# A change to a kernel

A Trainium2 kernel in raw Bass for eight cores. Each change is traced through the code before it is run; then its result is given, and at the end why.

## The inputs

From the reference program:

~~~python
D_MODEL = 2048
BATCH = 4
SEQ = 4096
DEPTH = 1
CONV_WIDTH = D_MODEL // 2
CONV_KERNEL = 31
ATTN_WIDTH = D_MODEL - CONV_WIDTH
N_HEADS = 16
HEAD_DIM = ATTN_WIDTH // N_HEADS
MIX_WIDTH = CONV_WIDTH + ATTN_WIDTH
DILATED_PATTERNS = ((128, 1), (512, 4), (2048, 16))
SPLITS = (CONV_WIDTH, CONV_WIDTH, CONV_WIDTH, ATTN_WIDTH, ATTN_WIDTH, ATTN_WIDTH, ATTN_WIDTH)
IN_WIDTH = sum(SPLITS)
SPLIT_POINTS = tuple(int(i) for i in np.cumsum(SPLITS)[:-1])
RMS_EPS = 1e-6
LN_EPS = 1e-5
MASK_VALUE = -1e30
def setup_inputs(seed: int = 0) -> dict:
    key = jax.random.key(seed)
    ks = jax.random.split(key, 13)
    f32 = jnp.float32
    nrm = lambda k, shape, scale: jax.random.normal(k, shape, f32) * scale
    return {
        "x": nrm(ks[0], (BATCH, SEQ, D_MODEL), 1.0),
        "norm_g": 1.0 + nrm(ks[1], (DEPTH, D_MODEL), 0.02),
        "w_in": nrm(ks[2], (DEPTH, D_MODEL, IN_WIDTH), D_MODEL ** -0.5),
        "conv_w": nrm(ks[3], (DEPTH, CONV_KERNEL, CONV_WIDTH), CONV_KERNEL ** -0.5),
        "conv_b": nrm(ks[4], (DEPTH, CONV_WIDTH), 0.01),
        "conv_norm_g": 1.0 + nrm(ks[5], (DEPTH, CONV_WIDTH), 0.02),
        "conv_norm_b": nrm(ks[6], (DEPTH, CONV_WIDTH), 0.01),
        "conv_pw_w": nrm(ks[7], (DEPTH, CONV_WIDTH, CONV_WIDTH), CONV_WIDTH ** -0.5),
        "conv_pw_b": nrm(ks[8], (DEPTH, CONV_WIDTH), 0.01),
        "q_norm_g": 1.0 + nrm(ks[9], (DEPTH, HEAD_DIM), 0.02),
        "k_norm_g": 1.0 + nrm(ks[10], (DEPTH, HEAD_DIM), 0.02),
        "w_out": nrm(ks[11], (DEPTH, MIX_WIDTH, D_MODEL), MIX_WIDTH ** -0.5),
    }
~~~

## The kernel

This version passes the check below. Parts that the changes do not touch are left out, as marked.

~~~python
import numpy as np
import ml_dtypes
from contextlib import ExitStack
import concourse.bass as bass
import concourse.mybir as mybir
from concourse.bass_utils import run_bass_kernel_spmd
F32 = mybir.dt.float32
BF16 = mybir.dt.bfloat16
ALU = mybir.AluOpType
AF = mybir.ActivationFunctionType
D = 2048
S = 4096
NB = 4
TPC = 2048
TB = 1024
IN_W = 7168
COL = dict(val=0, glu=1024, gate=2048, q=3072, k=4096, v=5120, bg=6144)
RMS_EPS = 1e-6
# ... lines 19 to 25 stand in the diff
def in_time(ap):
    return ap.rearrange("p (r j) -> p j r", r=16)
def by_time(ap):
    return ap.rearrange("p (j r) -> p r j", r=16)
def sl(start, count, step=1):
    return slice(start, start + (count - 1) * step + 1, step)
class Signal:
# ... lines 33 to 35 left out
    def tick(self, *key):
        self.n += self.step
        self.values[key] = self.n
        return self.sem, self.step
    def at(self, *key):
        return self.sem, self.known.get(key, 1)
    def now(self):
        return self.sem, self.n
# ... lines 44 to 46 left out
    def make(self, name, step=1):
        s = Signal(self.es.enter_context(self.nc.semaphore(name)), step, self.known.get(name, {}))
        self.all[name] = s
        return s
    def table(self):
        return {n: s.values for n, s in self.all.items()}
class Psum:
# ... lines 54 to 56 left out
        self.before, self.place, self.known = [None] * 8, {}, known
        self.uses = [0] * 12
    def take(self, key, unit):
        banks = (unit,) if unit < 8 else (2 * unit - 16, 2 * unit - 15)
        held = {self.before[b] for b in banks if self.before[b]}
        self.uses[unit] += 1
        self.place[key] = (unit, self.uses[unit])
        for b in banks:
            self.before[b] = self.place[key]
        return [(self.free_sem[u], n) for u, n in sorted(held)]
# ... lines 67 to 70 left out
    def freed(self, key):
        return self.free_sem[self.unit(key)], 1
    def full(self, key):
        unit, n = self.known.get(key, (8, 1))
        return self.full_sem[unit], n
    def done(self, key):
        unit, n = self.known.get(key, (8, 1))
        return self.free_sem[unit], n
# ... lines 79 to 81 left out
    def at(self, name, shape, dt, off):
        self.n += 1
        size = int(np.prod(shape[1:])) * (2 if dt == BF16 else 4)
        end = off + (size + 31) // 32 * 32
        assert end <= SB_END, (name, end)
        return self.nc.alloc_sbuf_tensor_at(f"{name}_{self.n}", list(shape), dt, offset=off), end
def build_once(known, known_units):
    nc = bass.Bass("TRN2", target_bir_lowering=False)
    dt_in = lambda name, shape, dt=F32: nc.dram_tensor(name, list(shape), dt, kind="ExternalInput").ap()
# ... lines 91 to 98 stand in the diff
    flag_d = dt_in("flag", [128, 1])
# ... lines 100 to 110 stand in the diff
    P = Psum(sg, known_units)
    mem = Mem(nc)
    pos = SB_BASE
    def keep(name, shape, dt):
        nonlocal pos
        t, pos = mem.at(name, shape, dt, pos)
        return t
    hTA = keep("hT", [128, 16, TB], BF16)
    wbuf, wpw = [], []
    for i in range(3):
        wpw.append(mem.at(f"wbufpw{i}", [128, 8, 1024], BF16, pos)[0])
        wbuf.append(keep(f"wbuf{i}", [128, 16, 512], BF16))
    hTB = mem.at("hTB", [128, 16, TB], BF16, pos)[0]
# ... lines 124 to 138 stand in the diff
    wkv = wbuf + [wkv3]
    masks = mem.at("masks", [128, 4, 1024], BF16, SB_END - 8192)[0]
    def region(specs, start):
        out, p = {}, start
        for name, count, shape, dt in specs:
            ts = []
            for i in range(count):
                t, p = mem.at(name + (str(i) if count > 1 else ""), shape, dt, p)
                ts.append(t)
            out[name] = ts if count > 1 else ts[0]
        return out, p
    NORM_SPEC = [("xt", 3, [128, D], F32), ("xn", 2, [128, D], BF16), ("gbt", 1, [128, D], F32), ("ss", 2, [128, 1], F32),
                 ("rs", 2, [128, 1], F32)]
    KV_SPEC = [("vnat", 1, [128, 8, 8, 2, 66], BF16), ("ksq", 2, [128, TB], BF16), ("kln", 2, [128, TB], F32),
               ("kTo", 2, [128, TB], BF16)]
# ... lines 154 to 167 stand in the diff
    atb2, pa = region([("vt", 2, [128, NVT, 132], BF16), ("pt", 6, [128, 1024], BF16), ("acc", 4, [128, TB], F32),
                       ("sgb", 2, [128, TB], BF16), ("kTw", 2, [128, 3 * TB], BF16)], pq)
    atb.update(atb2)
    otb, _ = region([("xr", 3, [128, 512], F32), ("ot", 2, [128, 512], F32)], SB_END - 8192 - 10240)
# ... lines 172 to 175 left out
    def bank(b):
        return PP[b // 2][:, (b % 2) * 512:(b % 2) * 512 + 512]
    def bank_bf(b):
        return PPb[b // 2][:, (b % 2) * 1024:(b % 2) * 1024 + 1024].rearrange("p (c t) -> p c t", c=8)
    def pair(key):
        return PP[P.unit(key) - 8]
    consts_in = sg.make("consts_in", 16)
    vec05_made = sg.make("vec05_made")
# ... lines 184 to 196 left out
    v_stored = sg.make("v_stored", 16)
# ... lines 198 to 210 stand in the diff
    var_made = sg.make("var_made")
    rstd_ln = sg.make("rstd_ln")
    rstd_made = sg.make("rstd_made")
    y_centred = sg.make("y_centred")
# ... lines 215 to 220 stand in the diff
    vt_in = [sg.make(f"vt_in{i}", 16) for i in range(2)]
# ... lines 222 to 234 left out
    ot_out = [sg.make(f"ot_out{i}", 16) for i in range(2)]
# ... lines 236 to 242 left out
    def weight(stage, blk, kind, i=0):
# ... lines 244 to 260 left out
    def norm_act(e):
        for it in range(34):
# ... lines 263 to 272 left out
            if it < 32:
# ... lines 274 to 280 left out
                e.activation(out=nb["rs"][i][:], in_=nb["ss"][i][:], func=AF.Ln, bias=RMS_EPS,
                             scale=1.0 / D).then_inc(*s0_ln.tick(it))
# ... lines 283 to 327 left out
        blk = ORDER[i]
# ... lines 329 to 346 left out
        def proj(hp, half):
            key = ("k", blk, hp)
            if half == 0:
                if i == 0 and hp % 4 == 0:
                    e.wait_ge(*kv_w_in[2 + hp // 4].at())
                for s in P.take(key, 8 + hp % 2):
                    e.wait_ge(*s)
            for c in range(16):
                m = e.matmul(pair(key)[:, half * 512:half * 512 + 512], lhsT=wkv[2 + hp // 4][:, c, (hp % 4) * 128:(hp % 4) * 128 + 128],
                             rhs=H[:, c, half * 512:half * 512 + 512], start=(c == 0), stop=(c == 15))
            if half == 1:
                m.then_inc(*P.filled(key))
        proj(0, 0)
        proj(0, 1)
        for hp in range(8):
# ... lines 362 to 374 left out
    def kv_act(e, i, bg):
        blk = ORDER[i]
# ... lines 377 to 390 left out
        for hp in range(8):
# ... lines 392 to 402 left out
            e.activation(out=kvb["kln"][j][:].rearrange("p (j r) -> p j r", r=16), in_=in_time(pair(kn)[:]), func=AF.Ln,
                         bias=RMS_EPS, scale=1.0 / 64).then_inc(*P.freed(kn))
            e.wait_ge(*P.done(kn))
            e.activation(out=kvb["kln"][j][:], in_=kvb["kln"][j][:], func=AF.Exp, scale=-0.5).then_inc(*kexp_made.tick(blk, hp))
    def kv_dve(e, i, bg):
        blk = ORDER[i]
        vnat = kvb["vnat"]
        ones_v = vnat[:].rearrange("p t g h e -> p (t g h) e")[:, :, 64:66]
        if i == 0:
            e.memset(ones_v, 1.0).then_inc(*ones_set.tick(0, 0))
            e.wait_ge(*ones_set.now())
            e.tensor_scalar(out=ones_v, in0=ones_v, scalar1=flag[:, 0:1], scalar2=None, op0=ALU.mult).then_inc(*ones_set.tick(0))
            for _ in range(3):
                next(bg)
        for tt in range(8):
# ... lines 418 to 423 left out
            e.wait_ge(*P.full(key))
            e.tensor_copy(out=vnat[:, tt, 4:8, :, 0:64],
                          in_=bank(P.unit(key)).rearrange("p (g h e) -> p g h e", h=2, e=64)).then_inc(*P.freed(key))
        for hp in range(8):
# ... lines 428 to 432 left out
            elif i:
                e.wait_ge(*k_stored[j].at(ORDER[i - 1], hp + 6))
            e.scalar_tensor_tensor(out=kvb["kTo"][j][:].rearrange("p (j r) -> p j r", r=16), in0=in_time(pair(key)[:]),
# ... lines 436 to 443 stand in the diff
            for _ in range(2):
                next(bg, None)
        for tt in range(8):
            norm_steps(bg, i, tt)
            if i == 2:
                for half in range(2):
                    e.wait_ge(*P.done(("tr", 23, half)))
                e.dma_start(out=h_s[:, 2 * tt:2 * tt + 2], in_=hTB[:, 2 * tt:2 * tt + 2]
                            ).then_inc(*(h_stored.tick() if tt == 7 else h_stored.tick(tt)))
        for cb in range(2):
            e.wait_ge(*P.done(("v", blk, cb, 7)))
            e.wait_ge(*P.done(("v", blk, cb, 6)))
            e.wait_ge(*P.done(("v", blk, cb, 5)))
# ... lines 457 to 460 left out
        for hp in range(8):
            norm_steps(bg, i, 8 + hp)
# ... lines 463 to 468 stand in the diff
                wb, w_ok, n = weight("conv", blk, kind, c // 4)
                e.wait_ge(*w_ok)
                key = (kind, blk, c)
                for s in P.take(key, u):
                    e.wait_ge(*s)
                for half in range(2):
                    for ck in range(16):
                        m = e.matmul(pair(key)[:, half * 512:half * 512 + 512], lhsT=wb[:, ck, (c % 4) * 128:(c % 4) * 128 + 128],
                                     rhs=hTA[:, ck, half * 512:half * 512 + 512], start=(ck == 0), stop=(ck == 15))
                m.then_inc(*P.filled(key))
                w_last[n] = key
        def halo(wi):
            for kind, name, b in (("hv", "val", 4), ("hg", "glu", 5)):
                wb, w_ok, n = weight("conv", blk, name, wi)
                e.wait_ge(*w_ok)
                key = (kind, wi)
                for s in P.take(key, b):
                    e.wait_ge(*s)
                for j in range(4):
                    for ck in range(16):
# ... lines 489 to 535 stand in the diff
                    m = e.matmul(pair(key)[:, half * 512:half * 512 + 512], lhsT=wb[:, ck, (c % 4) * 128:(c % 4) * 128 + 128],
# ... lines 537 to 553 stand in the diff
        if blk == 2:
            e.wait_ge(*v_stored.at(2))
            e.wait_ge(*k_stored[0].at(2, 6))
# ... lines 557 to 705 stand in the diff
            key = ("q", blk, hp)
            if half == 0:
                e.wait_ge(*w_ok)
                for s in P.take(key, 8 + hp % 2):
                    e.wait_ge(*s)
            for c in range(16):
                m = e.matmul(pair(key)[:, half * 512:half * 512 + 512], lhsT=wb[:, c, (hp % 4) * 128:(hp % 4) * 128 + 128],
                             rhs=hTA[:, c, half * 512:half * 512 + 512], start=(c == 0), stop=(c == 15))
# ... lines 714 to 723 stand in the diff
                e.wait_ge(*s)
            e.wait_ge(*qsq_made.at(blk, hp))
            for half in range(2):
# ... lines 727 to 733 stand in the diff
        for hp in range(8):
            key, qn, i = ("q", blk, hp), ("qn", blk, hp), hp % 2
            e.wait_ge(*P.full(key))
            if hp >= 2:
                e.wait_ge(*P.full(("qn", blk, hp - 2)))
            e.activation(out=qb["qsq"][i][:], in_=pair(key)[:], func=AF.Square).then_inc(*qsq_made.tick(blk, hp))
            e.wait_ge(*P.full(qn))
            if hp >= 2:
                e.wait_ge(*P.done(("q", blk, hp - 2)))
            e.activation(out=qb["qln"][i][:], in_=pair(qn)[:], func=AF.Ln, bias=RMS_EPS, scale=1.0 / 64).then_inc(*P.freed(qn))
# ... lines 744 to 750 stand in the diff
            e.scalar_tensor_tensor(out=mixT[:, 8 + hp, :], in0=pair(key)[:], scalar=qkg[:, 0:1], in1=qb["qln"][hp % 2][:],
                                   op0=ALU.mult, op1=ALU.mult).then_inc(*P.freed(key))
# ... lines 753 to 907 left out
    def attn_sp(e, blk):
        e0 = blk * TB
        lo = e0 - 2 * TB
        def load_k(hp):
            e.dma_start(out=atb["kTw"][hp % 2][:], in_=kT_s[hp, :, lo:e0 + TB]).then_inc(*k_in[hp % 2].tick(blk, hp))
        def load_v(hp, part):
# ... lines 914 to 917 left out
            else:
# ... lines 919 to 924 left out
                e.dma_start(out=vt[:, 37:45],
                            in_=v_s[e0:e0 + TB, hp, :].rearrange("(p r) e -> p r e", r=8)).then_inc(*sig.tick(blk, hp))
        e.wait_ge(*swish_made.at(blk, 7))
# ... lines 928 to 932 left out
                e.wait_ge(*k_stored[1].at(b, 7))
# ... lines 934 to 941 stand in the diff
            i = hp % 2
            for h in range(2):
                e.wait_ge(*P.done(("o", blk, hp, h, 1)))
# ... lines 945 to 956 left out
            e.wait_ge(*den_out.now())
# ... lines 958 to 963 left out
        def tile(n, chunks):
            cb, tt = n // 8, n % 8
            wb, w_ok, wn = weight("out", blk, "out", cb)
            if tt == 0 and chunks[0] == 0:
                e.wait_ge(*w_ok)
            key, b = ("out", blk, n), n % 6
            if chunks[0] == 0:
                for s in P.take(key, b):
                    e.wait_ge(*s)
            for c in chunks:
                m = e.matmul(bank(b), lhsT=mixT[:, c, tt * 128:(tt + 1) * 128], rhs=wb[:, c, :], start=(c == 0), stop=(c == 15))
            if chunks[-1] == 15:
                m.then_inc(*P.filled(key))
                w_last[wn] = key
# ... lines 978 to 1018 left out
    with es, nc.Block() as block:
        @block.tensor
        def _(e):
            e.wait_ge(*vec05_made.at())
# ... lines 1023 to 1031 left out
        def _(e):
# ... lines 1033 to 1035 left out
            e.wait_ge(*vec05_made.at())
            for blk in (2, 3):
                conv_act(e, blk)
                q_act(e, blk)
                attn_act(e, blk)
# ... lines 1041 to 1053 stand in the diff
                attn_dve(e, blk)
                out_dve(e, blk)
        @block.gpsimd
        def _(e):
            for n, kind in enumerate(("v", "v", "k", "k")):
                if n >= 2:
                    e.wait_ge(*x_in[0].at(3 * n - 3))
# ... lines 1061 to 1066 stand in the diff
                elif n == 2:
                    e.wait_ge(*P.full(("k", 2, 3)))
                else:
                    e.wait_ge(*P.full(w_last[n - 3]))
                if kind == "pw":
                    dst, src = wpw[n % 3], pw_d
                elif kind == "out":
                    dst, src = wbuf[n % 3], w_out[:, i * 512:i * 512 + 512]
                else:
                    dst, src = wbuf[n % 3], w_in[:, COL[kind] + i * 512:COL[kind] + i * 512 + 512]
                e.dma_start(out=dst[:], in_=src.rearrange("(c p) n -> p c n", p=128)).then_inc(*w_in_slot[n % 3].tick(n))
        @block.sync
# ... lines 1079 to 1090 stand in the diff
            e.wait_ge(*ot_out[1].now())
    return nc, sg.table(), P.place
# ... lines 1093 to 1095 left out
def _masks():
# ... lines 1097 to 1111 left out
    for c in range(2):
        places = np.array([4 * (u // 2) + 2 * c + u % 2 for u in range(8)])
        r8, j8 = np.repeat(places, 8)[None, :], np.tile(np.arange(8), 8)[None, :]
        r16, j16 = np.repeat(places, 16)[None, :], np.tile(np.arange(16), 8)[None, :]
        m[:, 2 + c, 0:64] = band(16 * j8 + r8 + 128 - a)
        m[:, 2 + c, 64:128] = band(16 * j8 + r8 - a)
# ... lines 1118 to 1140 stand in the diff
        **_consts(),
    )
    in_maps = []
    for c in range(8):
        b, half = c // 2, c % 2
        main = x[b, half * TPC:(half + 1) * TPC]
        halo = x[b, 0:TPC] if half == 1 else np.zeros((TPC, D), np.float32)
# ... lines 1148 to 1155 left out
        b, half = c // 2, c % 2
        out[b, half * TPC:(half + 1) * TPC] = res.results[c]["out"]
    return out
~~~

## The check

Each version is built for the chip and then run in the instruction-level simulator with its race detector on. The run must end, and the outputs must be finite and agree with the reference within bounds. A version can fail by a data race, a semaphore race, a deadlock, NaN or inf, wrong values, a read of memory that it has not written, or a refusal by the build. The simulator fills memory that was never written with NaN and refuses most reads of bytes that still belong to an earlier tile.

## Change 1, to the kernel above

~~~diff
--- before.py
+++ after.py
@@ -19,7 +19,6 @@
 LN_EPS = 1e-5
 SB_BASE = 16512
 SB_END = 229344
-NPE = 19
 NVT = 45
 def by_place(ap):
     return ap.rearrange("p (r j) -> p r j", r=16)
@@ -91,8 +90,9 @@
     xe = dt_in("xe", [2 * TPC, D])
     gb = dt_in("gb", [128, D])
     w_in = dt_in("w_in", [D, IN_W])
-    convw_d = dt_in("convw", [128, 8, 31])
-    vec_d = dt_in("vec", [128, 4, 8])
+    taps_d = dt_in("taps", [128, 8, 144])
+    vecq_d = dt_in("vecq", [128, 3, 32])
+    pwb_d = dt_in("pwb", [128, 8])
     qkg_d = dt_in("qkg", [128, 2])
     pw_d = dt_in("pw", [1024, 1024])
     w_out = dt_in("w_out", [D, D])
@@ -100,11 +100,14 @@
     masks_d = dt_in("masks", [128, 4, 1024], BF16)
     ident_d = dt_in("ident", [128, 128], BF16)
     onesbd_d = dt_in("onesbd", [128, 128], BF16)
-    onesf_d = dt_in("onesf", [128, 128], BF16)
+    onesq_d = dt_in("onesq", [128, 128], BF16)
+    identq_d = dt_in("identq", [128, 32], BF16)
     out_d = nc.dram_tensor("out", [TPC, D], F32, kind="ExternalOutput").ap()
     kT_s = nc.dram_tensor("kT_s", [8, 128, 2 * TPC], BF16, kind="Internal").ap()
     v_s = nc.dram_tensor("v_s", [2 * TPC, 8, 132], BF16, kind="Internal").ap()
     h_s = nc.dram_tensor("h_s", [128, 16, TB], BF16, kind="Internal").ap()
+    u_s = nc.dram_tensor("u_s", [2, 4, 32, 4, 264], BF16, kind="Internal").ap()
+    sw_s = nc.dram_tensor("sw_s", [2, 4, 32, 4, 256], BF16, kind="Internal").ap()
     d_s = nc.dram_tensor("d_s", [4, 1, TB], F32, kind="Internal").ap()
     es = ExitStack()
     sg = Signals(nc, es, known)
@@ -124,15 +127,16 @@
     mixT = keep("mixT", [128, 16, TB], BF16)
     ident = keep("ident", [128, 128], BF16)
     onesbd = keep("onesbd", [128, 128], BF16)
-    onesf = keep("onesf", [128, 128], BF16)
-    convw = keep("convw", [128, 8, 31], F32)
-    vec = keep("vec", [128, 4, 8], F32)
-    vec05 = keep("vec05", [128, 2, 8], F32)
-    vec025 = keep("vec025", [128, 2, 8], F32)
+    onesq = keep("onesq", [128, 128], BF16)
+    identq = keep("identq", [128, 32], BF16)
+    taps = keep("taps", [128, 8, 144], BF16)
+    vecq = keep("vecq", [128, 3, 32], F32)
+    vec05 = keep("vec05", [128, 2, 32], F32)
+    vec025 = keep("vec025", [128, 2, 32], F32)
     pwb05 = keep("pwb05", [128, 8], F32)
     qkg = keep("qkg", [128, 2], F32)
     flag = keep("flag", [128, 1], F32)
-    u_tail = keep("u_tail", [128, 8, 32], F32)
+    u_tail = keep("u_tail", [128, 8, 4, 8], BF16)
     arena = pos
     wkv3 = mem.at("wkv3", [128, 16, 512], BF16, SB_END - 16384)[0]
     htail = mem.at("htail", [128, 16, 32], BF16, SB_END - 16384 - 1024)[0]
@@ -154,14 +158,13 @@
     kvb, p0 = region(KV_SPEC, arena)
     nb, p1 = region(NORM_SPEC, p0)
     assert p1 <= SB_END - 16384 - 1024
-    cvy, py = region([("y", 1, [128, 8, TB], F32)], arena)
+    cvy, py = region([("y", 1, [128, 32, 256], F32)], arena)
     y = cvy["y"]
-    cvb, pc = region([("u", 2, [128, TB + 32], F32), ("ubf", 2, [128, TB + 32], BF16), ("th", 2, [128, TB], F32),
-                      ("hv", 2, [128, TB], F32), ("accA", 1, [128, TB], F32), ("wd", 2, [128, NPE, 128], BF16),
-                      ("hsg", 1, [128, 128], F32)], py)
-    lnb, pl = region([("ybf", 2, [128, TB], BF16), ("ysq", 2, [128, TB], BF16), ("mean", 1, [128, TB], F32),
-                      ("rstd", 1, [128, TB], F32), ("th2", 2, [128, TB], F32), ("vp", 2, [128, TB], F32),
-                      ("sga", 1, [128, 8, TB], BF16), ("gth", 1, [128, TB], F32)], py)
+    cvb, pc = region([("ybf", 2, [128, 4, 256], BF16), ("ysq", 2, [128, 4, 256], BF16), ("th", 1, [128, TB], F32),
+                      ("ubf", 2, [128, 4, 264], BF16), ("us", 2, [128, 4, 264], BF16), ("wt", 2, [128, 144, 32], BF16)], py)
+    lnb, pl = region([("th2", 2, [128, 4, 256], F32), ("vp", 2, [128, 4, 256], F32), ("gth", 1, [128, TB], F32),
+                      ("mean", 1, [128, 256], F32), ("tmp", 1, [128, 256], F32), ("rstd", 1, [128, 256], F32),
+                      ("swb", 2, [128, 4, 256], BF16), ("swT", 1, [128, 8, TB], BF16)], py)
     qb, pq = region([("qsq", 2, [128, TB], BF16), ("qln", 2, [128, TB], F32)], arena)
     atb, _ = region([("bth", 1, [128, TB], F32), ("inv", 1, [128, TB], F32), ("den", 2, [128, 2, 8], F32),
                      ("rden", 2, [128, 2, 8], F32)], arena)
@@ -198,13 +201,13 @@
     h_stored = sg.make("h_stored", 16)
     h_in = sg.make("h_in", 16)
     htail_made = sg.make("htail_made")
-    hsg_made = sg.make("hsg_made")
     tail_made = sg.make("tail_made")
     u_made = sg.make("u_made")
-    ubf_made = sg.make("ubf_made")
-    wd_made = sg.make("wd_made")
-    tap_y = sg.make("tap_y")
-    tap_a = sg.make("tap_a")
+    u_stored = sg.make("u_stored", 16)
+    u_in = [sg.make(f"u_in{i}", 16) for i in range(2)]
+    wt_made = sg.make("wt_made")
+    taps_in = sg.make("taps_in", 16)
+    taps_made = sg.make("taps_made")
     ybf_made = sg.make("ybf_made")
     ysq_made = sg.make("ysq_made")
     stat_added = sg.make("stat_added")
@@ -215,6 +218,8 @@
     y_scaled = sg.make("y_scaled")
     th2_made = sg.make("th2_made")
     vp_made = sg.make("vp_made")
+    sw_stored = sg.make("sw_stored", 16)
+    sw_in = sg.make("sw_in", 16)
     swish_made = sg.make("swish_made")
     gth_made = sg.make("gth_made")
     k_in = [sg.make(f"k_in{i}", 16) for i in range(2)]
@@ -436,8 +441,10 @@
                                    scalar=qkg[:, 1:2], in1=kvb["kln"][j][:].rearrange("p (j r) -> p j r", r=16),
                                    op0=ALU.mult, op1=ALU.mult).then_inc(*P.freed(key))
         if i == 1:
-            e.tensor_copy(out=htail[:].rearrange("p c (r j) -> p c r j", j=2),
-                          in_=hTA[:].rearrange("p c (r j) -> p c r j", j=64)[:, :, :, 62:64]).then_inc(*htail_made.tick())
+            for q in range(4):
+                m = e.tensor_copy(out=htail[:, :, 8 * q:8 * q + 8].rearrange("p c (j s) -> p c j s", s=4),
+                                  in_=hTA[:].rearrange("p c (s q j) -> p q c j s", q=4, j=64)[:, q, :, 62:64])
+            m.then_inc(*htail_made.tick())
     def kv_sp(e, i, bg):
         blk = ORDER[i]
         if i == 0:
@@ -463,6 +470,10 @@
             e.wait_ge(*P.done(("k", blk, hp)))
             e.dma_start(out=kT_s[hp, :, blk * TB:(blk + 1) * TB],
                         in_=kvb["kTo"][hp % 2][:]).then_inc(*k_stored[hp % 2].tick(blk, hp))
+    def of_phase(ap, q):
+        return ap.rearrange("p (s q j) -> p q j s", q=4, j=64)[:, q]
+    def by_steps(ap):
+        return ap.rearrange("p (j s) -> p s j", s=4)
     def conv_pe(e, blk):
         def proj(c):
             for kind, u in (("val", 8), ("glu", 9)):
@@ -489,47 +500,36 @@
                         m = e.matmul(bank(b)[:, 32 * j:32 * j + 32], lhsT=wb[:, ck, j * 128:(j + 1) * 128],
                                      rhs=htail[:, ck, :], start=(ck == 0), stop=(ck == 15))
                 m.then_inc(*P.filled(key))
-        if blk == 2:
-            e.wait_ge(*htail_made.at())
-            halo(0)
-        else:
-            e.wait_ge(*h_in.at())
-        proj(0)
-        for c in range(8):
-            if blk == 2 and c == 3:
-                halo(1)
-            if c + 1 < 8:
-                proj(c + 1)
+        def conv(c):
             key = ("cv", blk, c)
-            for s in P.take(key, 10 + c % 2):
+            for s in P.take(key, 10):
                 e.wait_ge(*s)
-            e.wait_ge(*ubf_made.at(blk, c))
-            e.wait_ge(*wd_made.at(blk, c))
-            for half in range(2):
-                for n_ in range(NPE):
-                    k = 31 - NPE + n_
-                    m = e.matmul(pair(key)[:, half * 512:half * 512 + 512], lhsT=cvb["wd"][c % 2][:, n_, :],
-                                 rhs=cvb["ubf"][c % 2][:, 2 + k + half * 512:2 + k + half * 512 + 512],
-                                 start=(n_ == 0), stop=(n_ == NPE - 1))
+            e.wait_ge(*u_in[c % 2].at(blk, c))
+            e.wait_ge(*wt_made.at(blk, c))
+            wt = cvb["wt"][c % 2][:].rearrange("k (x p) c -> k x (p c)", p=4)
+            for g in range(4):
+                for d in range(9):
+                    m = e.matmul(pair(key)[:, 256 * g:256 * g + 256], lhsT=wt[:, 9 * g + d, :],
+                                 rhs=cvb["us"][c % 2][:, g, 8 - d:264 - d], start=(d == 0), stop=(d == 8))
             m.then_inc(*P.filled(key))
-        for u, kind in ((8, "S"), (9, "Q")):
-            for s in P.take((kind, blk), u):
-                e.wait_ge(*s)
-        for c in range(8):
-            for kind, tile, ok in (("S", "ybf", ybf_made), ("Q", "ysq", ysq_made)):
+        def stats(c):
+            for kind, tile, ok, b in (("S", "ybf", ybf_made, 6), ("Q", "ysq", ysq_made, 7)):
+                if c == 0:
+                    for s in P.take((kind, blk), b):
+                        e.wait_ge(*s)
                 e.wait_ge(*ok.at(blk, c))
-                for half in range(2):
-                    m = e.matmul(pair((kind, blk))[:, half * 512:half * 512 + 512], lhsT=onesf[:],
-                                 rhs=lnb[tile][c % 2][:, half * 512:half * 512 + 512], start=(c == 0), stop=(c == 7))
+                for g in range(4):
+                    m = e.matmul(bank(b)[:, 0:256], lhsT=onesq[:], rhs=cvb[tile][c % 2][:, g, :],
+                                 start=(c == 0 and g == 0), stop=(c == 7 and g == 3))
                 if c == 7:
                     m.then_inc(*P.filled((kind, blk)))
             if c < 7:
                 m.then_inc(*stat_added.tick(blk, c))
-        for c in range(8):
+        def gate(c):
             wb, w_ok, n = weight("conv", blk, "gate", c // 4)
             e.wait_ge(*w_ok)
             key = ("gate", blk, c)
-            for s in P.take(key, 8 + (c + 2) % 4):
+            for s in P.take(key, 8 + c % 2 if c < 4 else 8 + c % 3):
                 e.wait_ge(*s)
             for half in range(2):
                 for ck in range(16):
@@ -537,17 +537,38 @@
                                  rhs=hTA[:, ck, half * 512:half * 512 + 512], start=(ck == 0), stop=(ck == 15))
             m.then_inc(*P.filled(key))
             w_last[n] = key
+        if blk == 2:
+            e.wait_ge(*htail_made.at())
+            halo(0)
+        else:
+            e.wait_ge(*h_in.at())
+        for c in range(8):
+            if blk == 2 and c == 4:
+                halo(1)
+            proj(c)
+            if c:
+                conv(c - 1)
+            if c >= 2:
+                stats(c - 2)
+        gate(0)
+        conv(7)
+        stats(6)
+        gate(1)
+        stats(7)
+        for c in range(2, 8):
+            gate(c)
+    def pw_pe(e, blk):
         wb, w_ok, n = weight("conv", blk, "pw")
         e.wait_ge(*w_ok)
-        e.wait_ge(*swish_made.at(blk, 7))
+        e.wait_ge(*sw_in.at(blk, 7))
         for co in range(8):
             key = ("pw", blk, co)
-            for s in P.take(key, 8 + (co + 2) % 4):
+            for s in P.take(key, 10 + co % 2):
                 e.wait_ge(*s)
             for half in range(2):
                 for ci in range(8):
                     m = e.matmul(pair(key)[:, half * 512:half * 512 + 512], lhsT=wb[:, ci, co * 128:(co + 1) * 128],
-                                 rhs=mixT[:, 8 + ci, half * 512:half * 512 + 512], start=(ci == 0), stop=(ci == 7))
+                                 rhs=lnb["swT"][:, ci, half * 512:half * 512 + 512], start=(ci == 0), stop=(ci == 7))
             m.then_inc(*P.filled(key))
             w_last[n] = key
     def conv_act(e, blk):
@@ -557,149 +578,180 @@
             e.wait_ge(*k_stored[1].at(2, 7))
         else:
             e.wait_ge(*mixb_made.at(2, 7, 1))
+        def squares(c):
+            e.wait_ge(*P.done(("cv", blk, c)))
+            if c >= 2:
+                e.wait_ge(*stat_added.at(blk, c - 2))
+            e.copy(out=cvb["ybf"][c % 2][:], in_=y[:, 4 * c:4 * c + 4, :]).then_inc(*ybf_made.tick(blk, c))
+            e.activation(out=cvb["ysq"][c % 2][:], in_=y[:, 4 * c:4 * c + 4, :], func=AF.Square).then_inc(*ysq_made.tick(blk, c))
         for c in range(8):
-            i = c % 2
+            if c:
+                e.wait_ge(*u_made.at(blk, c - 1))
             if blk == 2 and c % 4 == 0:
                 wi = c // 4
-                if wi:
-                    e.wait_ge(*P.done(("hv", wi - 1)))
                 e.wait_ge(*P.full(("hg", wi)))
-                e.activation(out=cvb["hsg"][:], in_=bank(5)[:, 0:128], func=AF.Tanh, scale=0.5).then_inc(*P.freed(("hg", wi)))
+                e.activation(out=cvb["th"][:, 0:128], in_=bank(5)[:, 0:128], func=AF.Tanh, scale=0.5).then_inc(*P.freed(("hg", wi)))
+                e.wait_ge(*P.done(("hv", wi)))
             e.wait_ge(*P.full(("glu", blk, c)))
-            if c >= 2:
-                e.wait_ge(*u_made.at(blk, c - 2))
-            e.activation(out=cvb["th"][i][:].rearrange("p (j r) -> p j r", r=16), in_=in_time(pair(("glu", blk, c))[:]),
-                         func=AF.Tanh, scale=0.5).then_inc(*P.freed(("glu", blk, c)))
-            e.activation(out=cvb["hv"][i][:].rearrange("p (j r) -> p j r", r=16), in_=in_time(pair(("val", blk, c))[:]),
-                         func=AF.Copy, scale=0.5).then_inc(*P.freed(("val", blk, c)))
-            if c >= 2:
-                e.wait_ge(*P.full(("cv", blk, c - 2)))
-            for n_ in range(NPE):
-                k = 31 - NPE + n_
-                m = e.activation(out=cvb["wd"][i][:, n_, :], in_=ident[:], func=AF.Copy, scale=convw[:, c, k:k + 1])
-            m.then_inc(*wd_made.tick(blk, c))
-            e.wait_ge(*u_made.at(blk, c))
-            e.copy(out=cvb["ubf"][i][:], in_=cvb["u"][i][:]).then_inc(*ubf_made.tick(blk, c))
-        e.wait_ge(*P.done(("cv", blk, 7)))
-        for c in range(8):
-            i = c % 2
-            if c >= 2:
-                e.wait_ge(*stat_added.at(blk, c - 2))
-            e.copy(out=lnb["ybf"][i][:], in_=y[:, c, :]).then_inc(*ybf_made.tick(blk, c))
-            e.activation(out=lnb["ysq"][i][:], in_=y[:, c, :], func=AF.Square).then_inc(*ysq_made.tick(blk, c))
-        e.wait_ge(*P.done(("Q", blk)))
-        e.activation(out=lnb["rstd"][:], in_=lnb["vp"][0][:], func=AF.Ln, bias=LN_EPS).then_inc(*rstd_ln.tick(blk))
-        e.wait_ge(*rstd_ln.now())
-        e.activation(out=lnb["rstd"][:], in_=lnb["rstd"][:], func=AF.Exp, scale=-0.5).then_inc(*rstd_made.tick(blk))
+            e.activation(out=cvb["th"][:], in_=pair(("glu", blk, c))[:], func=AF.Tanh,
+                         scale=0.5).then_inc(*P.freed(("glu", blk, c)))
+            if c:
+                squares(c - 1)
+        squares(7)
         if blk == 3:
             e.wait_ge(*ot_out[0].at(2, 30))
             e.wait_ge(*ot_out[1].at(2, 31))
-        for c in range(8):
-            i = c % 2
+        def gate(c):
             e.wait_ge(*P.full(("gate", blk, c)))
             if c:
                 e.wait_ge(*P.done(("gate", blk, c - 1)))
             e.activation(out=lnb["gth"][:], in_=pair(("gate", blk, c))[:], func=AF.Tanh, scale=0.5).then_inc(*gth_made.tick(blk, c))
+        e.wait_ge(*P.full(("S", blk)))
+        e.wait_ge(*P.full(("Q", blk)))
+        gate(0)
+        e.wait_ge(*P.done(("Q", blk)))
+        e.activation(out=lnb["rstd"][:], in_=lnb["tmp"][:], func=AF.Ln, bias=LN_EPS).then_inc(*rstd_ln.tick(blk))
+        e.wait_ge(*rstd_ln.now())
+        e.activation(out=lnb["rstd"][:], in_=lnb["rstd"][:], func=AF.Exp, scale=-0.5).then_inc(*rstd_made.tick(blk))
+        for c in range(8):
+            i = c % 2
             if c >= 2:
                 e.wait_ge(*swish_made.at(blk, c - 2))
             e.wait_ge(*y_scaled.at(blk, c))
-            e.activation(out=lnb["th2"][i][:], in_=y[:, c, :], func=AF.Tanh, scale=vec05[:, 0, c:c + 1],
-                         bias=vec05[:, 1, c:c + 1]).then_inc(*th2_made.tick(blk, c))
+            for g in range(4):
+                n = 4 * c + g
+                m = e.activation(out=lnb["th2"][i][:, g, :], in_=y[:, n, :], func=AF.Tanh, scale=vec05[:, 0, n:n + 1],
+                                 bias=vec05[:, 1, n:n + 1])
+            m.then_inc(*th2_made.tick(blk, c))
+            for g in range(4):
+                n = 4 * c + g
+                m = e.activation(out=lnb["vp"][i][:, g, :], in_=y[:, n, :], func=AF.Identity, scale=vec025[:, 0, n:n + 1],
+                                 bias=vec025[:, 1, n:n + 1])
+            m.then_inc(*vp_made.tick(blk, c))
+            if c + 1 < 8:
+                gate(c + 1)
     def conv_dve(e, blk):
         if blk == 2:
             e.wait_ge(*v_stored.at(2))
             e.wait_ge(*k_stored[0].at(2, 6))
             e.wait_ge(*k_stored[1].at(2, 7))
-        def merge(c):
+        def tap_weights(c):
+            if c >= 2:
+                e.wait_ge(*P.full(("cv", blk, c - 2)))
+            e.tensor_tensor(out=cvb["wt"][c % 2][:], in0=identq[:].unsqueeze(1).to_broadcast([128, 144, 32]),
+                            in1=taps[:, c, :].unsqueeze(2).to_broadcast([128, 144, 32]), op=ALU.mult).then_inc(*wt_made.tick(blk, c))
+        def taken(c):
             e.wait_ge(*P.full(("cv", blk, c)))
-            e.tensor_tensor(out=y[:, c, :], in0=pair(("cv", blk, c))[:], in1=y[:, c, :],
+            e.tensor_tensor(out=y[:, 4 * c:4 * c + 4, :], in0=pair(("cv", blk, c))[:].rearrange("p (g j) -> p g j", g=4),
+                            in1=vecq[:, 0, 4 * c:4 * c + 4].unsqueeze(2).to_broadcast([128, 4, 256]),
                             op=ALU.add).then_inc(*P.freed(("cv", blk, c)))
+        if blk == 2:
+            e.wait_ge(*taps_made.at())
+        tap_weights(0)
+        tap_weights(1)
         for c in range(8):
-            i = c % 2
-            u, yc, aa = cvb["u"][i], y[:, c, :], cvb["accA"]
+            ub = cvb["ubf"][c % 2]
             if blk == 2 and c % 4 == 0:
                 wi = c // 4
                 e.wait_ge(*P.done(("hg", wi)))
-                e.tensor_scalar(out=cvb["hsg"][:], in0=cvb["hsg"][:], scalar1=1.0, scalar2=0.5, op0=ALU.add,
-                                op1=ALU.mult).then_inc(*hsg_made.tick(wi))
-                e.wait_ge(*hsg_made.now())
                 e.wait_ge(*P.full(("hv", wi)))
-                for j in range(4):
-                    m = e.tensor_tensor(out=by_time(u_tail[:, c + j, :]), in0=by_place(bank(4)[:, 32 * j:32 * j + 32]),
-                                        in1=by_place(cvb["hsg"][:, 32 * j:32 * j + 32]), op=ALU.mult)
-                m.then_inc(*P.freed(("hv", wi)))
+                e.scalar_tensor_tensor(out=u_tail[:, c:c + 4].rearrange("p c q i -> p (c q i)"), in0=cvb["th"][:, 0:128],
+                                       scalar=1.0, in1=bank(4)[:, 0:128], op0=ALU.add, op1=ALU.mult).then_inc(*P.freed(("hv", wi)))
             if c >= 2:
-                e.wait_ge(*ubf_made.at(blk, c - 2))
+                e.wait_ge(*u_stored.at(blk, c - 2))
+            elif blk == 3:
+                e.wait_ge(*u_stored.at(2, c + 6))
             if blk == 2:
                 e.wait_ge(*P.done(("hv", c // 4)))
             else:
-                e.wait_ge(*tail_made.at(blk - 1, c))
-            e.tensor_copy(out=u[:, 0:32], in_=u_tail[:, c, :])
+                e.wait_ge(*tail_made.at(2, c))
+            e.tensor_copy(out=ub[:, :, 0:8], in_=u_tail[:, c])
+            e.wait_ge(*P.done(("glu", blk, c)))
+            for q in range(4):
+                m = e.scalar_tensor_tensor(out=ub[:, q, 8:264].rearrange("p (j s) -> p j s", s=4), in0=of_phase(cvb["th"][:], q),
+                                           scalar=1.0, in1=of_phase(pair(("val", blk, c))[:], q), op0=ALU.add, op1=ALU.mult)
+                if q == 2:
+                    m.then_inc(*u_made.tick(blk, c, 0))
+            m.then_inc(*P.freed(("val", blk, c)))
             e.wait_ge(*P.done(("val", blk, c)))
-            e.scalar_tensor_tensor(out=u[:, 32:32 + TB], in0=cvb["th"][i][:], scalar=1.0, in1=cvb["hv"][i][:], op0=ALU.add, op1=ALU.mult).then_inc(*u_made.tick(blk, c))
-            e.wait_ge(*u_made.now())
-            e.tensor_copy(out=u_tail[:, c, :], in_=u[:, TB:TB + 32]).then_inc(*tail_made.tick(blk, c))
-            e.tensor_scalar(out=yc, in0=u[:, 2:2 + TB], scalar1=convw[:, c, 0:1], scalar2=vec[:, 0, c:c + 1],
-                            op0=ALU.mult, op1=ALU.add).then_inc(*tap_y.tick(blk, c, 0))
+            e.tensor_copy(out=u_tail[:, c], in_=ub[:, :, 256:264]).then_inc(*u_made.tick(blk, c))
             if c:
-                e.wait_ge(*tap_y.at(blk, c - 1, "sum"))
-            e.tensor_scalar(out=aa[:], in0=u[:, 3:3 + TB], scalar1=convw[:, c, 1:2], scalar2=None,
-                            op0=ALU.mult).then_inc(*tap_a.tick(blk, c, 1))
-            for k in range(2, 31 - NPE):
-                if k % 2 == 0:
-                    e.wait_ge(*tap_y.now())
-                    e.scalar_tensor_tensor(out=yc, in0=u[:, 2 + k:2 + k + TB], scalar=convw[:, c, k:k + 1], in1=yc,
-                                           op0=ALU.mult, op1=ALU.add).then_inc(*tap_y.tick(blk, c, k))
-                else:
-                    e.wait_ge(*tap_a.now())
-                    e.scalar_tensor_tensor(out=aa[:], in0=u[:, 2 + k:2 + k + TB], scalar=convw[:, c, k:k + 1], in1=aa[:],
-                                           op0=ALU.mult, op1=ALU.add).then_inc(*tap_a.tick(blk, c, k))
-            e.wait_ge(*tap_y.now())
-            e.wait_ge(*tap_a.now())
-            e.tensor_tensor(out=yc, in0=yc, in1=aa[:], op=ALU.add).then_inc(*tap_y.tick(blk, c, "sum"))
-            if c >= 1:
-                merge(c - 1)
-        e.wait_ge(*tap_y.now())
-        merge(7)
-        mean, rstd, tmp = lnb["mean"], lnb["rstd"], lnb["vp"][0]
+                taken(c - 1)
+            if 1 <= c < 7:
+                tap_weights(c + 1)
+        taken(7)
+        mean, rstd, tmp = lnb["mean"], lnb["rstd"], lnb["tmp"]
+        if blk == 3:
+            e.wait_ge(*ot_out[0].at(2, 30))
+            e.wait_ge(*ot_out[1].at(2, 31))
+        e.wait_ge(*P.full(("S", blk)))
         e.wait_ge(*P.full(("Q", blk)))
-        e.tensor_scalar(out=mean[:], in0=pair(("S", blk))[:], scalar1=1.0 / 1024, scalar2=None,
+        e.tensor_scalar(out=mean[:], in0=bank(6)[:, 0:256], scalar1=1.0 / 1024, scalar2=None,
                         op0=ALU.mult).then_inc(*P.freed(("S", blk)))
         e.wait_ge(*P.done(("S", blk)))
         e.tensor_tensor(out=tmp[:], in0=mean[:], in1=mean[:], op=ALU.mult).then_inc(*var_made.tick(blk))
         e.wait_ge(*var_made.now())
-        e.scalar_tensor_tensor(out=tmp[:], in0=pair(("Q", blk))[:], scalar=1.0 / 1024, in1=tmp[:], op0=ALU.mult,
+        e.scalar_tensor_tensor(out=tmp[:], in0=bank(7)[:, 0:256], scalar=1.0 / 1024, in1=tmp[:], op0=ALU.mult,
                                op1=ALU.subtract).then_inc(*P.freed(("Q", blk)))
         if blk == 2:
             e.wait_ge(*h_stored.at())
-        else:
-            e.wait_ge(*ot_out[0].at(2, 30))
-            e.wait_ge(*ot_out[1].at(2, 31))
+        def each(ap):
+            return ap[:].unsqueeze(1).to_broadcast([128, 4, 256])
         for c in range(8):
             i = c % 2
-            yc, th2, vp = y[:, c, :], lnb["th2"][i], lnb["vp"][i]
-            e.tensor_tensor(out=yc, in0=yc, in1=mean[:], op=ALU.subtract).then_inc(*y_centred.tick(blk, c))
+            yc, th2, vp = y[:, 4 * c:4 * c + 4, :], lnb["th2"][i], lnb["vp"][i]
+            e.tensor_tensor(out=yc, in0=yc, in1=each(mean), op=ALU.subtract).then_inc(*y_centred.tick(blk, c))
             e.wait_ge(*y_centred.now())
             if c == 0:
                 e.wait_ge(*rstd_made.at(blk))
-            e.tensor_tensor(out=yc, in0=yc, in1=rstd[:], op=ALU.mult).then_inc(*y_scaled.tick(blk, c))
-            e.wait_ge(*y_scaled.now())
-            e.tensor_scalar(out=vp[:], in0=yc, scalar1=vec025[:, 0, c:c + 1], scalar2=vec025[:, 1, c:c + 1],
-                            op0=ALU.mult, op1=ALU.add).then_inc(*vp_made.tick(blk, c))
-            e.wait_ge(*vp_made.now())
+            e.tensor_tensor(out=yc, in0=yc, in1=each(rstd), op=ALU.mult).then_inc(*y_scaled.tick(blk, c))
+            e.wait_ge(*gth_made.at(blk, c))
+            e.scalar_tensor_tensor(out=mixT[:, c, :], in0=lnb["gth"][:], scalar=1.0, in1=pair(("gate", blk, c))[:],
+                                   op0=ALU.add, op1=ALU.mult).then_inc(*P.freed(("gate", blk, c)))
+            e.wait_ge(*vp_made.at(blk, c))
             e.wait_ge(*th2_made.at(blk, c))
-            e.scalar_tensor_tensor(out=mixT[:, 8 + c, :], in0=th2[:], scalar=1.0, in1=vp[:], op0=ALU.add,
+            if c >= 2:
+                e.wait_ge(*sw_stored.at(blk, c - 2))
+            e.scalar_tensor_tensor(out=lnb["swb"][i][:], in0=th2[:], scalar=1.0, in1=vp[:], op0=ALU.add,
                                    op1=ALU.mult).then_inc(*swish_made.tick(blk, c))
-            e.wait_ge(*gth_made.at(blk, c))
-            e.scalar_tensor_tensor(out=lnb["sga"][:, c, :], in0=lnb["gth"][:], scalar=1.0, in1=pair(("gate", blk, c))[:],
-                                   op0=ALU.add, op1=ALU.mult).then_inc(*P.freed(("gate", blk, c)))
-        for c in range(4, 8):
+    def pw_dve(e, blk):
+        for c in range(8):
             e.wait_ge(*P.done(("gate", blk, c)))
         for co in range(8):
             key = ("pw", blk, co)
             e.wait_ge(*P.full(key))
-            e.scalar_tensor_tensor(out=by_place(mixT[:, co, :]), in0=by_time(pair(key)[:]), scalar=pwb05[:, co:co + 1],
-                                   in1=by_place(lnb["sga"][:, co, :]), op0=ALU.add, op1=ALU.mult).then_inc(*P.freed(key))
+            for q in range(4):
+                out = mixT[:, co, :].rearrange("p (s q j) -> p q s j", q=4, j=64)[:, q]
+                m = e.scalar_tensor_tensor(out=out, in0=by_steps(pair(key)[:, 256 * q:256 * q + 256]), scalar=pwb05[:, co:co + 1],
+                                           in1=out, op0=ALU.add, op1=ALU.mult)
+            m.then_inc(*P.freed(key))
+    def conv_sp(e, blk):
+        for c in range(8):
+            us = cvb["us"][c % 2]
+            e.wait_ge(*u_made.at(blk, c))
+            if c >= 2:
+                e.wait_ge(*u_in[c % 2].at(blk, c - 2))
+            elif blk == 3:
+                e.wait_ge(*u_in[c % 2].at(2, c + 6))
+            e.dma_start(out=u_s[c % 2].rearrange("g c q j -> (g c) q j"), in_=cvb["ubf"][c % 2][:]).then_inc(*u_stored.tick(blk, c))
+            e.wait_ge(*u_stored.now())
+            if c >= 2:
+                e.wait_ge(*P.full(("cv", blk, c - 2)))
+            for q in range(4):
+                e.dma_start(out=us[32 * q:32 * q + 32], in_=u_s[c % 2, :, :, q, :].rearrange("g c j -> c g j")
+                            ).then_inc(*(u_in[c % 2].tick(blk, c) if q == 3 else u_in[c % 2].tick(blk, c, q)))
+        for c in range(8):
+            e.wait_ge(*swish_made.at(blk, c))
+            if c >= 2:
+                e.wait_ge(*sw_in.at(blk, c - 2))
+            elif blk == 3:
+                e.wait_ge(*sw_in.at(2, c + 6))
+            e.dma_start(out=sw_s[c % 2].rearrange("q c g j -> (q c) g j"), in_=lnb["swb"][c % 2][:]).then_inc(*sw_stored.tick(blk, c))
+            e.wait_ge(*sw_stored.now())
+            for g in range(4):
+                e.dma_start(out=lnb["swT"][32 * g:32 * g + 32, c, :].rearrange("p (q j) -> p q j", q=4),
+                            in_=sw_s[c % 2, :, :, g, :].rearrange("q c j -> c q j")
+                            ).then_inc(*(sw_in.tick(blk, c) if g == 3 else sw_in.tick(blk, c, g)))
     def q_pe(e, blk):
         def proj(hp, half):
             wb, w_ok, n = weight("attn", blk, "q", hp // 4)
@@ -714,10 +766,12 @@
             if half == 1:
                 m.then_inc(*P.filled(key))
                 w_last[n] = key
-        proj(0, 0)
-        proj(0, 1)
+        for hp in range(2):
+            proj(hp, 0)
+            proj(hp, 1)
+        pw_pe(e, blk)
         for hp in range(8):
-            if hp + 1 < 8:
+            if 1 <= hp < 7:
                 proj(hp + 1, 0)
             key = ("qn", blk, hp)
             for s in P.take(key, 10):
@@ -727,7 +781,7 @@
                 m = e.matmul(pair(key)[:, half * 512:half * 512 + 512], lhsT=onesbd[:],
                              rhs=qb["qsq"][hp % 2][:, half * 512:half * 512 + 512], start=True, stop=True)
             m.then_inc(*P.filled(key))
-            if hp + 1 < 8:
+            if 1 <= hp < 7:
                 proj(hp + 1, 1)
     def q_act(e, blk):
         e.wait_ge(*swish_made.at(blk, 7))
@@ -744,7 +798,7 @@
             e.wait_ge(*P.done(qn))
             e.activation(out=qb["qln"][i][:], in_=qb["qln"][i][:], func=AF.Exp, scale=-0.5).then_inc(*qexp_made.tick(blk, hp))
     def q_dve(e, blk):
-        e.wait_ge(*P.full(("pw", blk, 7)))
+        pw_dve(e, blk)
         for hp in range(8):
             key = ("q", blk, hp)
             e.wait_ge(*qexp_made.at(blk, hp))
@@ -934,8 +988,7 @@
         for hp in range(2):
             load_v(hp, 0)
             load_v(hp, 1)
-        e.wait_ge(*P.done(("pw", blk, 6)))
-        e.wait_ge(*P.done(("pw", blk, 7)))
+        e.wait_ge(*P.full(("pw", blk, 7)))
         load_k(0)
         load_k(1)
         for hp in range(8):
@@ -1041,13 +1094,16 @@
         @block.vector
         def _(e):
             e.wait_ge(*consts_in.at())
-            e.tensor_scalar(out=pwb05[:], in0=vec[:, 3, :], scalar1=0.5, scalar2=None, op0=ALU.mult).then_inc(*vec05_made.tick(0))
-            e.tensor_scalar(out=vec025[:], in0=vec[:, 1:3, :], scalar1=0.25, scalar2=None, op0=ALU.mult).then_inc(*vec05_made.tick(1))
-            e.tensor_scalar(out=vec05[:], in0=vec[:, 1:3, :], scalar1=0.5, scalar2=None, op0=ALU.mult).then_inc(*vec05_made.tick())
+            e.tensor_scalar(out=pwb05[:], in0=pwb05[:], scalar1=0.5, scalar2=None, op0=ALU.mult).then_inc(*vec05_made.tick(0))
+            e.tensor_scalar(out=vec025[:], in0=vecq[:, 1:3, :], scalar1=0.25, scalar2=None, op0=ALU.mult).then_inc(*vec05_made.tick(1))
+            e.tensor_scalar(out=vec05[:], in0=vecq[:, 1:3, :], scalar1=0.5, scalar2=None, op0=ALU.mult).then_inc(*vec05_made.tick())
             e.wait_ge(*vec05_made.now())
             norm = norm_dve(e)
             for i in range(4):
                 kv_dve(e, i, norm)
+                if i == 0:
+                    e.wait_ge(*taps_in.at())
+                    e.tensor_scalar(out=taps[:], in0=taps[:], scalar1=0.5, scalar2=None, op0=ALU.mult).then_inc(*taps_made.tick())
             for blk in (2, 3):
                 conv_dve(e, blk)
                 q_dve(e, blk)
@@ -1061,6 +1117,7 @@
                 first = COL[kind] + n % 2 * 512
                 e.dma_start(out=wkv[n][:], in_=w_in[:, first:first + 512].rearrange("(c p) n -> p c n", p=128)
                             ).then_inc(*kv_w_in[n].tick())
+            e.dma_start(out=taps[:], in_=taps_d).then_inc(*taps_in.tick())
             for n, (stage, blk, kind, i) in enumerate(loads):
                 if n < 2:
                     e.wait_ge(*P.full(("v", 2, n, 7)))
@@ -1079,12 +1136,13 @@
         def _(e):
             norm = norm_sp(e)
             next(norm)
-            for n, (dst, src) in enumerate(((ident, ident_d), (onesbd, onesbd_d), (onesf, onesf_d), (convw, convw_d),
-                                            (vec, vec_d), (qkg, qkg_d), (flag, flag_d))):
-                e.dma_start(out=dst[:], in_=src).then_inc(*(consts_in.tick() if n == 6 else consts_in.tick(n)))
+            for n, (dst, src) in enumerate(((ident, ident_d), (onesbd, onesbd_d), (onesq, onesq_d), (identq, identq_d),
+                                            (vecq, vecq_d), (pwb05, pwb_d), (qkg, qkg_d), (flag, flag_d))):
+                e.dma_start(out=dst[:], in_=src).then_inc(*(consts_in.tick() if n == 7 else consts_in.tick(n)))
             for i in range(4):
                 kv_sp(e, i, norm)
             for blk in (2, 3):
+                conv_sp(e, blk)
                 attn_sp(e, blk)
                 out_sp(e, blk)
             e.wait_ge(*ot_out[0].now())
@@ -1118,23 +1176,36 @@
         for t in range(7):
             m[:, 2 + c, 128 + 128 * t:256 + 128 * t] = band(16 * j16 + r16 - a)
     return m
+def _taps(w):
+    a = np.zeros((4, 32, 8, 4, 9, 4), np.float32)
+    wg = w.reshape(31, 8, 4, 32)
+    for q in range(4):
+        for d in range(9):
+            for p in range(4):
+                k = 30 - (4 * d + p - q)
+                if 0 <= k <= 30:
+                    a[q, :, :, :, d, p] = wg[k].transpose(2, 0, 1)
+    return np.ascontiguousarray(a.reshape(128, 8, 144))
 def _consts():
     bf = ml_dtypes.bfloat16
     onesbd = np.zeros((128, 128), np.float32)
     onesbd[:64, :64] = 1
     onesbd[64:, 64:] = 1
     return dict(masks=_masks().astype(bf), ident=np.eye(128, dtype=np.float32).astype(bf),
-                onesbd=onesbd.astype(bf), onesf=np.ones((128, 128), np.float32).astype(bf))
+                onesbd=onesbd.astype(bf), onesq=np.kron(np.eye(4, dtype=np.float32), np.ones((32, 32), np.float32)).astype(bf),
+                identq=np.tile(np.eye(32, dtype=np.float32), (4, 1)).astype(bf))
 def kernel(x, norm_g, w_in, conv_w, conv_b, conv_norm_g, conv_norm_b, conv_pw_w, conv_pw_b,
            q_norm_g, k_norm_g, w_out):
     f = lambda a: np.ascontiguousarray(np.asarray(a, dtype=np.float32))
     x = f(x)
+    cq = lambda v: np.tile(f(v)[0].reshape(32, 32).T, (4, 1))
     cm = lambda v: np.ascontiguousarray(f(v)[0].reshape(8, 128).T)
     shared = dict(
         gb=np.ascontiguousarray(np.broadcast_to(f(norm_g)[0], (128, D))),
         w_in=f(w_in)[0],
-        convw=np.ascontiguousarray(f(conv_w)[0].reshape(31, 8, 128).transpose(2, 1, 0)),
-        vec=np.ascontiguousarray(np.stack([cm(conv_b), cm(conv_norm_g), cm(conv_norm_b), cm(conv_pw_b)], axis=1)),
+        taps=_taps(f(conv_w)[0]),
+        vecq=np.ascontiguousarray(np.stack([cq(conv_b), cq(conv_norm_g), cq(conv_norm_b)], axis=1)),
+        pwb=cm(conv_pw_b),
         qkg=np.ascontiguousarray(np.stack([np.tile(f(q_norm_g)[0], 2), np.tile(f(k_norm_g)[0], 2)], axis=1)),
         pw=f(conv_pw_w)[0],
         w_out=f(w_out)[0],
~~~

### Trace

1. Hunks in order.
- NPE goes. Inputs become `taps`, `vecq`, `pwb`, `onesq`, `identq`; DRAM scratch `u_s` and `sw_s` gain two slots each.
- SBUF constants, `cvb` and `lnb` are resized; `u_tail` becomes [8,4,8] bf16.
- Semaphores: `u_stored`, `u_in[2]`, `wt_made`, `taps_in`, `taps_made`, `sw_stored`, one `sw_in`.
- `htail` is stored by phase.
- `conv_pe` does all taps on TensorE in unit 10, with sums in banks 6 and 7 and gates in units 8 to 10; `pw_pe` moves into `q_pe`, units 10 and 11.
- `conv_act` and `conv_dve` are rewritten; `pw_dve` and `conv_sp` are new.
- `attn_sp` waits for `P.full(("pw", blk, 7))`; constants load under new names; `_taps` is new on the host.

2. Is there space? `arena`: 16512+32768+49152+32768 = 131200, plus 4640 of constants (256+256+256+64+2304+384+256+256+32+32+32+512) = 135840. `y` ends at 168608. `cvb` adds 4096+4096+4096+4224+4224+18432 = 39168, ending at 207776. `lnb` adds 8192+8192+4096+3072+4096+16384 = 44032, ending at 212640. `SB_END` is 229344, so both fit.

3. Do the overlays collide? `lnb` reaches past `htail` at 211936, but `swT` is filled after the convolution has finished with `htail`. `kTw` spans 204704 to 216992, over `swT` at 196256 to 212640; the new `P.full(("pw", blk, 7))` wait precedes `load_k`. `vt` ends at 171936, inside `th2[0]`, and `swish_made.at(blk, 7)` precedes it.

4. Are the taps right? A place is (s, q, j), so time is 16j+4s+q; `of_phase` yields index 4j+s within phase q. Output phase p at J reads input phase q at J-d, lag 4d+p-q, tap 30-lag, as `_taps` has it. The slice `8 - d:264 - d` is 256 wide at d=0 and d=8. The weights form 36 blocks of 128 columns, and `9 * g + d` ends at 35. `cq` puts channel 32n+cc in column n, which matches y row `4 * c + g`. The dropped 0.5 on `val` comes back through `taps` times 0.5. Values hold.

5. Do the taps arrive? The gpsimd load casts F32 to BF16; the Trainium skill's DMA page allows casts on that path. `taps_in` is waited before scaling, and `taps_made` before `tap_weights(0)`.

6. PSUM in `conv_pe`: `halo(1)` at c=4 takes banks 4 and 5 after cv(2), which DVE freed in trip 3 by `taken(c - 1)`. conv(3) then takes unit 10 after hv and hg are freed. Sums accumulate in separate banks 6 and 7, with start only at c=0, g=0, so neither clears the other. Gates use units 8,9,8,9,9,10,8,9, each through `P.take`.

7. Can trips block? ACT at trip c waits `u_made(c-1)`, writes `th`, frees glu(c), then does squares(c-1). DVE at trip c takes glu(c), publishes `u_made(c)`, then does taken(c-1). PE does proj(c), conv(c-1), stats(c-2). squares(7) needs stats(5), issued at PE trip 7. In the tail, gate(2) in unit 8 needs gate(0), which DVE frees after `y_scaled(0)`; ACT's `gate(0)` comes before the rstd work. `pw_pe` comes after q(0) and q(1), before qn(0). No cycle among printed lines. The weight-load list is left out.

8. The first scratch trip, `u_s`. For c=0, the store follows `u_made`, `e.wait_ge(*u_stored.now())` waits, and four loads go to `u_in[0]`, reaching 64. c=1 uses `u_in[1]`. At c=2, `u_in[c % 2].at(blk, c - 2)` waits for 64 on `u_in[0]`, where only the loads of c=0 have been issued. At c=7 it is `u_in[1]` again, with the loads of c=5 the last issued. In block 3 the first trips wait for c+6 of block 2. Each count has one set of increments, and this closes.

9. The second scratch trip, `sw_s`: does `sw_in` have the same split? It is `sg.make("sw_in", 16)`, a single semaphore. Run by hand:
- c=0: store, wait `sw_stored` 16, four loads issued; `sw_in.at(blk,0)` is 64.
- c=1: wait swish 1, store to slot 1, wait `sw_stored` 32, four more loads issued on the same semaphore; `at(blk,1)` is 128. No line between has waited on `sw_in` for the loads of c=0.
- c=2: `e.wait_ge(*sw_in.at(blk, c - 2))` waits for 64 with eight loads issued.

10. Can the 64 come from other increments? By count alone, three loads of c=0 with one of c=1, or partial counts from all eight, reach it. Does being on one queue order them? The Trainium skill's DMA page says completion is not FIFO per issuing engine, that an intermediate count does not identify which bytes landed, and asks for one semaphore per in-flight slot. Does waiting for the store of c=1 cover it? That wait counts `sw_stored`, a write to slot 1. So the wait can perhaps be met by different increments.

11. Consequence, if so: the c=2 store to `sw_s[0]` may overwrite bytes a load of c=0 still reads. That data race would follow from a loose wait. It would recur at c=3 (wait 128, loads of c=1 and c=2 issued) through c=7. Block 3's c=0 waits for c=6 of block 2, but `pw_pe` had waited for the full total of block 2, and later work depends on it.

12. The last consumer, `e.wait_ge(*sw_in.at(blk, 7))`, waits for all issued increments and is exact. `swb` reuse waits for `sw_stored` of c-2, and each store is awaited before the next, so that is exact too.

13. Other new operands: `bank(6)` and `bank(7)` are read by DVE with one PSUM input per instruction; `th` with `val` is one SBUF and one PSUM input. APs have at most three free dims. No build refusal is visible.

14. Weighing: the only open fault is likely the single `sw_in`, with two trips of loads on one count, reached at c=2 of block 2's second loop. The wait there looks ambiguous on the structure itself. The forecast is a semaphore race at that wait, with a data race on `sw_s` as the nearest alternative.

Verdict before the run: it fails with a semaphore race (chance of passing: 8 in 100).

### Result

The version deadlocked.

~~~text
DeadlockException: Deadlock detected!
simulate(): machine quiescent with 5 timeline(s) still parked — deadlock:
  Core 0: DVE is stuck at I-15121 (EventSemaphore, just before kernel.py:668): tail_made (Sem151) is 0 and must be >= 1. Nothing found on this core adds to it.
  Core 0: ACT is stuck at I-13501 (EventSemaphore, just before kernel.py:596): u_made (Sem152) is 16 and must be >= 18. DVE I-15126 (TensorScalarPtr, kernel.py:671) would add 1, but comes 5 instructions after I-15121, where DVE is stuck; 15 more instructions would add to it.
  Core 0: PL is stuck at I-15867 (EventSemaphore, just before kernel.py:1134): psum_full8 (Sem108) is 80 and must be >= 83. PE I-7926 (Matmult, kernel.py:487) would add 1, but comes 32 instructions after I-7894, where PE is stuck; 61 more instructions would add to it.
  Core 0: PE is stuck at I-7894 (EventSemaphore, just before kernel.py:487): psum_free8 (Sem120) is 79 and must be >= 80. ACT I-13725 (Activation, kernel.py:905) would add 1, but comes 224 instructions after I-13501, where ACT is stuck; 62 more instructions would add to it.
  Core 0: SP is stuck at I-16596 (EventSemaphore, just before kernel.py:736): u_made (Sem152) is 16 and must be >= 18. DVE I-15126 (TensorScalarPtr, kernel.py:671) would add 1, but comes 5 instructions after I-15121, where DVE is stuck; 15 more instructions would add to it.
~~~

## Trying a fix

DVE stands in block 3, trip 0, at `e.wait_ge(*tail_made.at(2, c))`: `tail_made` is 0, must be 1, and nothing adds to it. The change made the `u_tail` copy tick `u_made` instead of `tail_made`. With no entry for the key, `at` falls back to 1. Block 2 gave 16 `u_made` ticks; ACT and SP need 18, from the copy behind DVE's wait. PE and PL stand behind them. The wait must name the copy's new signal, `u_made.at(2, c)`; a second tick is not needed. The single `sw_in` of steps 9 to 11 is a separate matter: loads of two trips share a count. It gets one semaphore per slot, as `u_in` has, with `pw_pe` waiting for both.

~~~diff
--- before.py
+++ after.py
@@ -220,5 +220,5 @@
     vp_made = sg.make("vp_made")
     sw_stored = sg.make("sw_stored", 16)
-    sw_in = sg.make("sw_in", 16)
+    sw_in = [sg.make(f"sw_in{i}", 16) for i in range(2)]
     swish_made = sg.make("swish_made")
     gth_made = sg.make("gth_made")
@@ -561,5 +561,6 @@
         wb, w_ok, n = weight("conv", blk, "pw")
         e.wait_ge(*w_ok)
-        e.wait_ge(*sw_in.at(blk, 7))
+        e.wait_ge(*sw_in[0].at(blk, 6))
+        e.wait_ge(*sw_in[1].at(blk, 7))
         for co in range(8):
             key = ("pw", blk, co)
@@ -665,5 +666,5 @@
                 e.wait_ge(*P.done(("hv", c // 4)))
             else:
-                e.wait_ge(*tail_made.at(2, c))
+                e.wait_ge(*u_made.at(2, c))
             e.tensor_copy(out=ub[:, :, 0:8], in_=u_tail[:, c])
             e.wait_ge(*P.done(("glu", blk, c)))
@@ -744,7 +745,7 @@
             e.wait_ge(*swish_made.at(blk, c))
             if c >= 2:
-                e.wait_ge(*sw_in.at(blk, c - 2))
+                e.wait_ge(*sw_in[c % 2].at(blk, c - 2))
             elif blk == 3:
-                e.wait_ge(*sw_in.at(2, c + 6))
+                e.wait_ge(*sw_in[c % 2].at(2, c + 6))
             e.dma_start(out=sw_s[c % 2].rearrange("q c g j -> (q c) g j"), in_=lnb["swb"][c % 2][:]).then_inc(*sw_stored.tick(blk, c))
             e.wait_ge(*sw_stored.now())
@@ -752,5 +753,5 @@
                 e.dma_start(out=lnb["swT"][32 * g:32 * g + 32, c, :].rearrange("p (q j) -> p q j", q=4),
                             in_=sw_s[c % 2, :, :, g, :].rearrange("q c j -> c q j")
-                            ).then_inc(*(sw_in.tick(blk, c) if g == 3 else sw_in.tick(blk, c, g)))
+                            ).then_inc(*(sw_in[c % 2].tick(blk, c) if g == 3 else sw_in[c % 2].tick(blk, c, g)))
     def q_pe(e, blk):
         def proj(hp, half):
~~~

The count for `u_made.at(2, c)` is at most 16, already reached, so DVE passes and publishes 17 and 18 for ACT and SP. Each `sw_in` slot has four loads in flight at most before its next wait, and both totals cover `swT` for PE. One more semaphore is used. The remaining risk is block 3, whose overlays and left-out loads were never run to the end; a hidden race there is possible but no printed line shows one. Chance of passing: 72 in 100.

The patched version passed the check.

The run confirms that block 3 now ends; the patched version was not run on a chip. The `u_made` hunk cures the deadlock and keeps a true order on `u_tail`. The `sw_in` hunks are not proven to be needed, as no run reported the shared count. They let the store of a trip overlap the loads of the trip before; waiting for `c - 1` on one semaphore would give that overlap up. `tail_made` stays allocated, unused.

## Why change 1 failed

A wait needs a line that raises its semaphore. Before the change the copy into `u_tail` ended in `.then_inc(*tail_made.tick(blk, c))`, so the wait with `blk - 1` was met by the copy of block 2. The wait on the copy's new signal also marks a same-engine read-after-write, and the Trainium skill's VectorE page says that the DRAIN after each op does not make such a pair safe. A chip would hang too: no instruction raises the count.

The trace in hindsight. Step 7 failed. It asked "Can trips block?" and answered "No cycle among printed lines", but a wait with no producer needs no cycle. Its sentence that DVE at trip c publishes `u_made(c)` is false in block 3, where DVE stands before the copy in trip 0. Step 1 listed new semaphores and never `tail_made`, and no step visited the wait on it. Searching the diff for `tail_made.tick` finds only a removed line, while `sg.make("tail_made")` and the wait remain; `at` with its default of 1 then shows the outcome.

The `sw_in` finding of steps 9 to 11 and 14 was not reported, though block 2 runs those lines before the deadlock. It does not hold here: the next trip's loads are issued after the wait on `sw_stored` for a store that stands behind the counted loads on the same queue, and the DMA page says that an engine's increment lands only after every earlier write from that engine. It was not run on a chip. The patched version splits the semaphore, and its pass does not show that the split was needed to pass. Step 14 was wrong to call it the only open fault and to rank it as the first failure: a wait that can never be met stands in block 3, and block 2 ran the `sw_in` lines without a report. The space and unit counts of steps 2, 3 and 6 recount correctly.

To carry over. When a change moves a completion tick from one semaphore to another, search for every remaining wait on the old name and check that some line still ticks that key, in later blocks too; here a lookup with a default of 1 hid the missing producer until run time.
